# A change to a kernel

A Trainium2 kernel in raw Bass. Each change is traced through the code before it is run; then its result is given, and at the end why.

## The inputs

From the reference program:

~~~python
D_MODEL = 1024
BATCH = 1
SEQ = 512
DEPTH = 1
EPS = 1e-6
POOL_WINDOWS = (2, 4, 8, 16)
POOL_GROUPS = 4
POOL_WIDTH = D_MODEL // 2
POOL_GROUP_DIM = POOL_WIDTH // POOL_GROUPS
DN_HEADS = 8
DN_HEAD_DIM = 128
DN_WIDTH = DN_HEADS * DN_HEAD_DIM
CONV_WIDTH = 4
CHUNK = 64
PEER_HEADS = 8
N_KEYS = 128
N_EXPERTS = N_KEYS * N_KEYS
PEER_TOPK = 16
PEER_HALF = 128
PEER_QUERY_DIM = 2 * PEER_HALF
PEER_BLOCK = 64
SPLIT_POINTS = (
    POOL_WIDTH,
    POOL_WIDTH + 3 * DN_WIDTH,
    POOL_WIDTH + 4 * DN_WIDTH,
    POOL_WIDTH + 4 * DN_WIDTH + DN_HEADS,
    POOL_WIDTH + 4 * DN_WIDTH + 2 * DN_HEADS,
    POOL_WIDTH + 4 * DN_WIDTH + 2 * DN_HEADS + D_MODEL,
)
IN_COLS = POOL_WIDTH + 4 * DN_WIDTH + 2 * DN_HEADS + 2 * D_MODEL
HEAD_DIM = 64
NSA_HEADS = 8
NSA_KV_HEADS = 2
SWA_HEADS = 8
SWA_KV_HEADS = 2
CMP_BLOCK = 32
CMP_STRIDE = 16
CMP_HIDDEN = 256
SLC_BLOCK = 64
N_SELECT = 16
NSA_WINDOW = 512
SWA_WINDOW = 128
Q_BLOCK = 128
RMS_EPS = 1e-6
NEG = -1e30
def setup_inputs(seed=0):
    out = dict(first_inputs(seed))
    for name, value in second_inputs(seed + 1).items():
        if name != "x":
            out[name + "_2"] = value
    return out
def setup_inputs(seed=0):
    import zlib
    import numpy as np
    out = dict(_drawn_inputs(seed))
    spreads = {}
    factors = {'b_ada_2': 4.03, 'g_post_2': 2.67, 'pe_cmp_k_2': 64.0, 'pe_cmp_v_2': 8.0}
    for name, (base, spread) in spreads.items():
        noise = np.random.default_rng([zlib.crc32(name.encode()), seed]).standard_normal(out[name].shape)
        drawn = base * np.exp(spread * noise) if base else spread * noise
        out[name] = __import__('jax').numpy.asarray(drawn.astype(out[name].dtype))
    for name, factor in factors.items():
        out[name] = (out[name] * factor).astype(out[name].dtype)
    return out
~~~

## The kernel

This version passes the check below. Parts that the changes do not touch are left out, as marked.

~~~python
import numpy as np
import concourse.bass as bass
from concourse import mybir
from contextlib import ExitStack
D = 1024
S = 512
P = 128
KT = D // P
TT = S // P
HEADS = 8
HD = 128
TOPK = 16
RING = 8
EPS = 1e-6
# ... lines 15 to 20 stand in the diff
CONST = {}
_at = 0
for _n, _w in (("ident", P), ("ones", P), ("upper", P), ("iota", P), ("strict", P), ("block", LEVELS * P),
# ... lines 24 to 43 left out
N_STREAM = _at
class Steps:
    def __init__(self, sem, names):
# ... lines 47 to 57 stand in the diff
        def sem(name):
            return ctx.enter_context(nc.semaphore(name))
        consts = sb("consts", N_CONST)
        params = sb("params", N_PARAM)
        acts_at = -(-nc.sbuf_base // 32) * 32
        acts = sb("acts", 2 * KT * S)
# ... lines 64 to 67 left out
        work_at = -(-nc.sbuf_base // 32) * 32
        work = sb("work", 31600)
        ps = ctx.enter_context(nc.psum_tensor("ps", [P, 8, 512], f32))
# ... lines 71 to 76 left out
        ident, ones, upper, iota = (const(n) for n in ("ident", "ones", "upper", "iota"))
        def view(base, at, *dims):
            n = int(np.prod(dims))
            assert at + n <= base.shape[1], (at, dims)
            v = base[:, at:at + n]
            if len(dims) == 1:
                return v
            names = "abcd"[:len(dims)]
            return v.rearrange(f"p ({' '.join(names)}) -> p {' '.join(names)}", **dict(zip(names, dims)))
# ... lines 86 to 90 left out
        XT = view(acts, 0, KT, S)
        XN = view(acts, KT * S, KT, S)
# ... lines 93 to 132 left out
        TOP, POS, PF = r2.take(TT, 8, TOPK), r2.take(TT, 8, TOPK), r2.take(2, TT, 8, TOPK)
        SEL, EQ = r2.take(2, TT, 128), r2.take(2, 2048)
        GSUM = r2.take(TT, 8)
        TR = Region(work, 31600 - 1536)
        I1T, I2T, GTT = TR.take(S), TR.take(S), TR.take(S)
        r3 = Region(work)
        ONE_A, ONE_B = r3.take(16, P), r3.take(16, P)
        ADA_PART = (0, 32)
        ADA_ROWS = view(work, 0, 16 * P)
        GB = r3.take(2, EXPERTS_A, BLOCK_T)
        def split_at(name, base, at, *dims):
# ... lines 144 to 153 stand in the diff
        X_LO, RING_LO = split_at("xn_lo", acts_at, KT * S, KT, S), split_at("ring_lo", ring_at, 0, RING, 1024)
        X_HI1, W_HI1 = split_at("xn_hi_1", acts_at, 0, KT, S), split_at("w_hi_1", work_at, IN_HI, 2, 1024)
        BA_HI, BA_LO = split_at("ba_hi", work_at, IN_HI + 2048, KT * 16), split_at("ba_lo", work_at, IN_HI + 2176, KT * 16)
        r5 = Region(work)
        QA, ZZ, GT2, KD = r5.take(8, S), r5.take(8, S), r5.take(16, S), r5.take(3, 2, S)
        at2 = r5.at
        SQ1 = view(work, 0, KT, S)
        Z_HI, Z_LO = split_at("delta_hi", work_at, 0, KT, S), split_at("delta_lo", work_at, 24 * S, KT, S)
        M_HI1, W_HID = split_at("merged_hi_1", work_at, 8 * S, KT, S), split_at("w_hi_d", work_at, 16 * S, 2, 1024)
        O_HI, O_LO = split_at("attn_hi", work_at, 8 * S, 8, S), split_at("attn_lo", work_at, 0, 8, S)
        M_HI2 = split_at("merged_hi_2", work_at, at2, KT, S)
        W_HI3 = split_at("w_hi_3", work_at, at2 + 3 * TT * S, 2, 1024)
        KK, XC = r5.take(5, S), r5.take(2, 2, S)
        X_HI2, W_HI2 = split_at("xn_hi_2", work_at, r5.at, KT, S), split_at("w_hi_2", work_at, r5.at + KT * S, 2, 1024)
# ... lines 168 to 200 left out
        sc_done, sc_ready, topk_done, cand_ready = (sem(n) for n in (
            "sc_done", "sc_ready", "topk_done", "cand_ready"))
        cand_used, eq_ready, eq_mul, sel_ready = sem("cand_used"), sem("eq_ready"), sem("eq_mul"), sem("sel_ready")
        i1f_ready = sem("i1f_ready")
        gd_ready, ge_ready, gate_ready = sem("gd_ready"), sem("ge_ready"), sem("gate_ready")
        turned, turned_read = sem("turned"), sem("turned_read")
        onehot_a, onehot_b, gated_a = sem("onehot_a"), sem("onehot_b"), sem("gated_a")
        ada_rows, ada_turned = sem("ada_rows"), sem("ada_turned")
# ... lines 209 to 214 stand in the diff
        norm_part, xn_hi, xn_lo = sem("norm_part"), sem("xn_hi"), sem("xn_lo")
        tile_hi, tile_lo, ba_hi, ba_lo = sem("tile_hi"), sem("tile_lo"), sem("ba_hi"), sem("ba_lo")
        dup_done, xc_ready, cb_ready = sem("dup_done"), sem("xc_ready"), sem("cb_ready")
# ... lines 218 to 242 left out
        def nth(base, later):
            return base[0] if later is None else later * base[1] + base[0]
# ... lines 245 to 253 left out
        def _(sp):
            sp.wait_ge(x_part[3], 16)
            for s in range(RING):
                sp.dma_start(ring[:, s, :], stream[s, :, :]).then_inc(w_loaded[s], 16)
# ... lines 258 to 263 left out
            for n in range(RING * (loops + 1), N_STREAM):
                sp.wait_ge(tile_done, n - RING + 1)
                sp.dma_start(ring[:, n % RING, :], stream[n, :, :]).then_inc(w_loaded[n % RING], 16)
        @block.gpsimd
        def _(pool):
# ... lines 269 to 277 left out
            for g in range(4):
                pool.wait_ge(bank_free[g], 1)
                src = XA[:, g, :]
                for x in range(g + 1):
                    dst = pool_tmp[:, x % 2, :]
# ... lines 283 to 290 left out
            own = [0, 0]
            for r in range(HEADS // 2):
                def each(fn, steps=1):
                    for p in range(2):
                        if own[p]:
                            pool.wait_ge(dG[p].sem, own[p])
# ... lines 297 to 324 left out
            for d in range(KT):
                pool.wait_ge(bank_free[d % 4], (60 + d) // 4 + 1)
                g_.tensor_tensor(XN[:, d, :], GT[:, d, :], GT[:, 8 + d, :], ALU.add).then_inc(merged, 1)
            for h in range(8):
# ... lines 329 to 332 left out
                g_.tensor_tensor(CAND[:, :, 0:64].rearrange("p c (a b) -> p c a b", a=4),
                                 over(a[:, :, 0:4], 3, 16), over(b, 2, 4), ALU.add)
                g_.tensor_tensor(CAND[:, :, 64:112].rearrange("p c (a b) -> p c a b", a=12),
                                 over(a[:, :, 4:16], 3, 4), over(b[:, :, 0:4], 2, 12), ALU.add).then_inc(cand_ready, 1)
            pool.wait_ge(i1f_ready, 1)
            for x in range(8):
                c, z = divmod(x, 2)
                pool.wait_ge(eq_ready, x + 1)
# ... lines 341 to 347 stand in the diff
                    g_.tensor_tensor(rows, rows, over(GTT[:, ds(j * 16 + u, 4)], 2, P), ALU.mult)\
                        .then_inc(gated_a, 1)
            def load(g, par):
# ... lines 351 to 365 stand in the diff
                src = KK[g * 64:(g + 1) * 64, :, :]
                pool.dma_start(XC[0:64, :, g, :], src[:, 0:2, :]).then_inc(xc_ready, 16)
                pool.dma_start(XC[64:128, :, g, 0:S - 1], src[:, 0:2, 1:S]).then_inc(xc_ready, 16)
# ... lines 369 to 379 left out
            for d in range(KT):
                pool.wait_ge(bank_free[(137 + d) % 4], (137 + d) // 4 + 1)
                g_.tensor_tensor(XN[:, d, :], GT2[:, d, :], GT2[:, 8 + d, :], ALU.add).then_inc(merged, 1)
            pool.wait_ge(dup_done, 64)
        @block.scalar
        def _(act):
# ... lines 386 to 392 left out
            def tile_high(n0, t, dst, i=None):
# ... lines 394 to 397 left out
                nc.scalar.activation(dst[:, t % 2, :], ring[:, n % RING, :], ACT.Copy).then_inc(tile_hi, 1)
            def x_high(k, src, dst):
                nc.scalar.activation(dst[:, k, :], src[:, k, :], ACT.Copy).then_inc(xn_hi, 1)
            def square(k, src, dst):
                nc.scalar.activation(dst[:, k, :], src[:, k, :], ACT.Square).then_inc(norm_sq, 1)
# ... lines 403 to 405 left out
            for q in range(4):
                act.dma_start(view(acts, q * 2 * S, 2 * S), x_in[:, q * 2 * S:(q + 1) * 2 * S]).then_inc(x_part[q], 16)
            act.dma_start(params[:, :], params_in).then_inc(par_loaded, 16)
            act.dma_start(consts[:, :], consts_in).then_inc(par_loaded, 16)
# ... lines 410 to 415 left out
            nc.scalar.activation(BA_HI, param("w_ba"), ACT.Copy).then_inc(ba_hi, 1)
# ... lines 417 to 421 left out
            for m in range(4):
                act.wait_ge(tile_done, m + 1)
                tile_high(0, m + 2, W_HI1)
                take(m, XA[:, m, 16:], ACT.Copy).then_inc(bank_free[m % 4], 1)
            def raw_of(y, i=None):
# ... lines 427 to 430 left out
                take(4 + y, RAW[:, y % 2, 3:], ACT.Copy).then_inc(bank_free[y % 4], 1)
# ... lines 432 to 469 left out
            own = [0, 0]
# ... lines 471 to 474 left out
            for r in range(HEADS // 2):
                def each(fn, steps=1):
                    for p in range(2):
                        if own[p]:
                            act.wait_ge(dA[p].sem, own[p])
# ... lines 480 to 490 left out
                def ktok(p, h, s, b):
                    act.wait_ge(dT[p].sem, dT[p].done(r, "turn"))
                    nc.scalar.activation(four(s.kt), ps[:, b, :], ACT.Copy).then_inc(dA[p].sem, 1)
# ... lines 494 to 500 left out
                def lts(p, h, s, b):
                    act.wait_ge(dT[p].sem, dT[p].done(r, "lt"))
                    nc.scalar.activation(four(s.df), ps[:, b + 1, :], ACT.Copy).then_inc(dA[p].sem, 1)
# ... lines 504 to 509 left out
                for l in range(1, LEVELS):
                    def x(p, h, s, b):
                        act.wait_ge(dT[p].sem, dT[p].done(r, f"x{l}"))
                        nc.scalar.activation(four(s.x), ps[:, b, :], ACT.Copy).then_inc(dA[p].sem, 1)
                    each(x)
                for c in range(TT):
                    def vn(p, h, s, b):
                        act.wait_ge(dT[p].sem, dT[p].done(r, f"v{c}"))
                        nc.scalar.activation(s.vn, ps[:, b + 1, 0:P], ACT.Copy).then_inc(dA[p].sem, 1)
                    each(vn)
                def osq(p, h, s, b):
                    act.wait_ge(dV[p].sem, dV[p].done(r, f"o{TT - 1}"))
                    for c in range(TT):
                        last = nc.scalar.activation(s.x[:, c, :], s.t[:, c, :], ACT.Square,
                                                    accum_out=s.oss[:, c:c + 1])
# ... lines 525 to 530 left out
            act.dma_start(view(acts, 0, KT * S), x_in).then_inc(x_loaded, 16)
# ... lines 532 to 535 left out
            for t in range(DN_TILES):
# ... lines 537 to 542 left out
                else:
                    d = t - KT
                    act.wait_ge(bank_free[d % 4], (68 + d) // 4 + 1)
                    square(d, XT, SQ1)
            act.dma_start(keys.rearrange("p a b -> p (a b)"), keys_in).then_inc(keys_loaded, 16)
            root(1)
            for hz in range(17):
                if hz < 16:
                    act.wait_ge(tile_done, STREAM["query"] + hz + 1)
                    take(76 + hz, QP[:, hz, :], ACT.Copy).then_inc(bank_free[hz % 4], 1)
                if hz:
                    q = hz - 1
                    act.wait_ge(sc_done, q + 1)
                    if q >= 2:
# ... lines 557 to 562 stand in the diff
            nc.scalar.activation(zero_exp[:, 0:1], ea[:, 0:1], ACT.Copy).then_inc(gate_out, 4)
            nc.scalar.activation(zero_exp[:, 1:2], ea[:, 0:1], ACT.Copy).then_inc(gate_written[0], 16)
# ... lines 565 to 574 stand in the diff
                        for q in range(4):
                            act.wait_ge(token_mm, cc * (32 * 4) + j * 16 + (par * 64 + 4 * (q + 1) + 16))
                            nc.scalar.activation(
                                GB[:, par, :, ds(j * 16 + 4 * q, 4)],
                                ps[:, 4 + q, :].rearrange("p (t i) -> p i t", t=4), ACT.Copy)\
                                .then_inc(gate_out, 1)
                    act.wait_ge(gate_out, cc * 32 + (16 * (par + 1) + 4))
                    act.dma_start(gate_dram[ds(cc * 2 + par, 1), :, :, :].rearrange("o p i t -> p (o i t)"),
                                  GB[:, par, :, :].rearrange("p i t -> p (i t)")).then_inc(gate_written[par], 16)
            act.wait_ge(tile_done, STREAM["ada"] + 24)
            for p0, n in zip(ADA_PART, (16, 8)):
                last = nc.scalar.activation(ADA_ROWS[p0:p0 + 1, 0:n * P],
                                            ps[p0:p0 + 1, 0:n // 4, :].rearrange("p b n -> p (b n)"), ACT.Copy)
            last.then_inc(ada_rows, 1)
            act.wait_ge(x_lo, 1)
            e0 = STREAM["experts"]
            def high(n, dst, freed, i):
                act.wait_ge(w_loaded[n % RING], nth((16 * (n // RING + 1), 32), i))
                if freed is not None:
                    act.wait_ge(tile_done, nth((freed + 1, 16), i))
                nc.scalar.activation(dst, ring[:, n % RING, :], ACT.Copy).then_inc(split_hi, 1)
            def high_down(g, e, i=None):
                n = down_tile(g, e)
                freed = n - 2 if e >= 2 else (down_tile(g - 1, e + 2) if g else None)
                high(n, DH[:, e % 2, :], freed, i)
            def high_up(g, e, i=None):
                n = e0 + 8 * g + 8 + e if g < 31 else e0 + 252 + e
                high(n, UH[:, e, :], n - 8 if 0 < g < 31 else (n - 4 if g == 31 else None), i)
            def acts_of(g, e, i=None):
# ... lines 604 to 613 stand in the diff
                for e in range(GROUP):
                    high_up(g, e, i)
                    if e < 2:
                        high_down(g + 1, e + 2, i)
                    acts_of(g + 1, e, i)
                if g < 30:
                    for e in range(2):
                        high_down(g + 2, e, i)
            for e in range(2):
                high_down(0, e)
            for e in range(GROUP):
                if e < 2:
                    high_down(0, e + 2)
                acts_of(0, e)
            for e in range(2):
                high_down(1, e)
# ... lines 630 to 641 stand in the diff
            root(2)
            for k in range(KT):
                act.wait_ge(final_part, k + 1)
                square(k, XT, XN)
# ... lines 646 to 649 left out
            for k in range(KT):
                act.wait_ge(norm_part, KT + k + 1)
                x_high(k, XN, X_HI2)
# ... lines 653 to 663 left out
            for u in range(5):
                act.wait_ge(tile_done, n0 + 33 + u)
                tile_high(n0, 34 + u, W_HI2)
                take(124 + u, KK[:, u, :], ACT.Copy).then_inc(bank_free[u % 4], 1)
# ... lines 668 to 682 left out
            def exps(u):
                kind, h = UNITS[u]
                par = u % 3
# ... lines 686 to 688 left out
                for i in range(TT):
                    w, _ = key_cols(kind, i)
                    last = nc.scalar.activation(SS[:, par, i, 0:w], SS[:, par, i, 0:w], ACT.Exp,
                                                bias=nm[:, par, i:i + 1], scale=NSA_SCALE,
                                                accum_out=den[:, par, i:i + 1])
                last.then_inc(at_exp, 1)
            def copies(u):
                kind, h = UNITS[u]
                par = u % 2
# ... lines 698 to 722 left out
            for t in range(OUT_TILES):
# ... lines 724 to 730 left out
                if t >= 8:
                    take(145 + t - 8, ZZ[:, t - 8, :], ACT.Copy).then_inc(bank_free[(145 + t - 8) % 4], 1)
# ... lines 733 to 736 left out
            act.dma_start(out, view(acts, 0, KT * S)).then_inc(out_written, 16)
            act.wait_ge(out_written, 16)
        @block.vector
        def _(dve):
# ... lines 741 to 759 left out
            def tile_low(n0, t, hi, i=None):
                n = n0 + t
                dve.wait_ge(tile_hi, nth((SPLIT_BEFORE[n0] + t + 1, 8), i))
                v.tensor_tensor(RING_LO[:, n % RING, :], ring[:, n % RING, :], hi[:, t % 2, :].bitcast(f32),
                                ALU.subtract).then_inc(tile_lo, 1)
            def x_low(j, k, src, hi, lo):
                dve.wait_ge(xn_hi, 8 * j + k + 1)
                v.tensor_tensor(lo[:, k, :], src[:, k, :], hi[:, k, :].bitcast(f32), ALU.subtract).then_inc(xn_lo, 1)
# ... lines 768 to 771 left out
            v.memset(zero_w, 0.0).then_inc(acc_done, 8)
            dve.wait_ge(par_loaded, 32)
            dve.wait_ge(acc_done, 8)
# ... lines 775 to 780 left out
            v.tensor_tensor(BA_LO, param("w_ba"), BA_HI.bitcast(f32), ALU.subtract).then_inc(ba_lo, 1)
# ... lines 782 to 814 left out
            own = [0, 0]
# ... lines 816 to 818 left out
            for r in range(HEADS // 2):
                def each(fn, steps=1):
                    for p in range(2):
                        if own[p]:
                            dve.wait_ge(dV[p].sem, own[p])
# ... lines 824 to 857 left out
                def level0(p, h, s, b):
                    dve.wait_ge(dA[p].sem, dA[p].done(r, "lts"))
                    link(v.tensor_tensor(s.tt, s.df, over(const("block")[:, 0:P], 1, TT), ALU.mult))
                    v.tensor_tensor(s.tt, over(ident, 1, TT), s.tt, ALU.subtract).then_inc(dV[p].sem, 1)
# ... lines 862 to 881 left out
                for c in range(TT):
                    def r_(p, h, s, b):
                        dve.wait_ge(dT[p].sem, dT[p].done(r, f"pq{c}"))
                        v.scalar_tensor_tensor(s.r, ps[:, b, 0:P], nbeg[:, c, h:h + 1], s.vb[:, c, :],
                                               ALU.mult, ALU.add).then_inc(dV[p].sem, 1)
                    def so(p, h, s, b):
# ... lines 888 to 893 left out
                        if c < TT - 1:
                            dve.wait_ge(dV[p].sem, dV[p].done(r, f"s{c - 1}"))
                            v.scalar_tensor_tensor(s.state, s.state, s.egl[:, c:c + 1], ps[:, b + 1, 2 * P:3 * P],
                                                   ALU.mult, ALU.add).then_inc(dV[p].sem, 1)
                        link(v.tensor_scalar(s.t[:, c, :], ps[:, b, P:2 * P], egc[:, c, h:h + 1], None, ALU.mult))
                        v.tensor_tensor(s.t[:, c, :], s.t[:, c, :], o, ALU.add).then_inc(dV[p].sem, 1)
# ... lines 900 to 902 left out
                def dg(p, h, s, b):
                    dve.wait_ge(dA[p].sem, dA[p].done(r, "oroot"))
                    link(v.reciprocal(s.ors, s.ors))
                    v.tensor_tensor(s.lk, over(ident, 1, TT), over(s.ors, 2, P), ALU.mult).then_inc(dV[p].sem, 1)
# ... lines 907 to 923 left out
            for d in range(KT):
# ... lines 925 to 927 left out
                v.tensor_tensor(XT[:, d, :], XT[:, d, :], ps[:, d % 4, :], ALU.add).then_inc(bank_free[d % 4], 1)
            for b in range(4):
                dve.wait_ge(bank_free[b], 19)
            norm(1, XT, XN, param("ffn_norm_w")).then_inc(norm_done, 1)
# ... lines 932 to 951 left out
            for q in range(16):
                dve.wait_ge(sc_ready, q + 1)
# ... lines 954 to 981 left out
            for x in range(8):
# ... lines 983 to 986 left out
                v.tensor_reduce(SEL[:, z, c, :], EQ[:, x % 2, :].rearrange("p (n j) -> p n j", j=16),
                                AX.X, ALU.add).then_inc(sel_ready, 1)
            dve.wait_ge(ge_ready, 1)
# ... lines 990 to 997 stand in the diff
                        v.tensor_tensor(one[:, u:u + 4, :], over(iota, 1, 4), over(key[:, ds(j * 16 + u, 4)], 2, P),
                                        ALU.is_equal).then_inc(ready, 1)
            e0 = STREAM["experts"]
            def low(index, n, hi, lo, i):
                dve.wait_ge(split_hi, nth((index + 1, 16), i))
                v.tensor_tensor(lo, ring[:, n % RING, :], hi.bitcast(f32), ALU.subtract).then_inc(split_lo, 1)
            def low_down(g, e, i=None):
                n = down_tile(g, e)
                low(e if g == 0 else 8 * (g - 1) + SPLIT_D[e], n, DH[:, e % 2, :], DL[:, e % 2, :], i)
            def low_up(g, e, i=None):
                n = e0 + 8 * g + 8 + e if g < 31 else e0 + 252 + e
                low(8 * g + SPLIT_U[e] if g < 31 else 252 + e, n, UH[:, e, :], UL[:, e, :], i)
            def weigh(g, e, i=None):
                if e == 0:
                    dve.wait_ge(gate_loaded[g % 2], nth((16 * (g // 2 + 1), 16), i))
                dve.wait_ge(gelu_done, nth((4 * g + e + 1, 8), i))
                ge = GE[:, e % 2, :]
                v.tensor_tensor(ge.rearrange("p (c t) -> p c t", t=BLOCK_T), ge.rearrange("p (c t) -> p c t", t=BLOCK_T),
                                GG[:, g % 2, :, e, :], ALU.mult).then_inc(prod_done, 1)
# ... lines 1017 to 1023 stand in the diff
                        dve.wait_ge(y_done, nth((7 * g + d + 1, 14), i))
# ... lines 1025 to 1032 stand in the diff
                        low_down(g + 1, e + 2, i)
                    weigh(g + 1, e, i)
# ... lines 1035 to 1049 stand in the diff
            for bank, a, b in ((6, 0, 16), (7, 16, 24)):
# ... lines 1051 to 1063 stand in the diff
            link(norm(3, XT, XN, g_eff))
            for k in range(KT):
                v.tensor_scalar(XN[:, k, :], XN[:, k, :], mod[:, k:k + 1], None, ALU.add).then_inc(norm_part, 1)
# ... lines 1067 to 1069 left out
            for k in range(KT):
                x_low(X_IN2, k, XN, X_HI2, X_LO)
            with dve.Fori(0, 4) as i:
# ... lines 1073 to 1084 left out
            def scale(u):
                kind, h = UNITS[u]
                par = u % 3
# ... lines 1088 to 1106 left out
                if kind == "swa":
                    link(v.tensor_scalar(mx[:, par, :], mx[:, par, :], NSA_SCALE, param("sinks")[:, h:h + 1],
                                         ALU.mult, ALU.max))
                    v.tensor_scalar(nm[:, par, :], mx[:, par, :], -1.0, None, ALU.mult).then_inc(at_scaled, 1)
                else:
                    v.tensor_scalar(nm[:, par, :], mx[:, par, :], -NSA_SCALE, None, ALU.mult).then_inc(at_scaled, 1)
            def factors(u):
                kind, h = UNITS[u]
                par = u % 3
                dve.wait_ge(at_exp, u + 1)
                if kind == "swa":
                    link(v.tensor_tensor(den[:, par, :], den[:, par, :], esink[:, par, :], ALU.add))
                    v.reciprocal(fac[:, par, :], den[:, par, :]).then_inc(at_fac, 1)
# ... lines 1120 to 1124 left out
                v.tensor_tensor(fac[:, par, :], fac[:, par, :], gn[:, :, b], ALU.mult).then_inc(at_fac, 1)
# ... lines 1126 to 1169 left out
        def _(pe):
# ... lines 1171 to 1181 left out
            def three(o, wh, wl, xh, xl, first, last):
                mm(o, wh, xh, first, False)
                mm(o, wh, xl, False, False)
                return mm(o, wl, xh, False, last)
            def project_split(n0, t, m, j, wh, x, i=None):
                s = (n0 + t) % RING
                pe.wait_ge(tile_lo, nth((SPLIT_BEFORE[n0] + t + 1, 8), i))
                if m >= 4:
                    pe.wait_ge(bank_free[m % 4], m // 4 if i is None else i * 2 + m // 4)
                for k in range(KT):
                    if i is None:
                        pe.wait_ge(xn_lo, 8 * j + k + 1)
                    ks = slice(k * P, (k + 1) * P)
# ... lines 1195 to 1205 left out
            def project_half_split(n0, t, m, k0):
                s = (n0 + t) % RING
                pe.wait_ge(tile_lo, SPLIT_BEFORE[n0] + t + 1)
                for o in range(2):
                    pe.wait_ge(bank_free[(m + o) % 4], (m + o) // 4)
                    for k in range(4):
                        pe.wait_ge(xn_lo, 8 * X_ATTN + k0 + k + 1)
                        ks = slice(o * 512 + k * P, o * 512 + (k + 1) * P)
# ... lines 1214 to 1240 left out
            for c in range(TT):
                cs = slice(c * P, (c + 1) * P)
                for k in range(KT):
                    ks = slice(k * 16, (k + 1) * 16)
# ... lines 1245 to 1334 left out
            for hz in range(17):
                if hz < 16:
                    project(STREAM["query"] + hz, 76 + hz, XN)
                if hz:
                    q = hz - 1
                    pe.wait_ge(bank_free[(76 + q) % 4], (76 + q) // 4 + 1)
                    if q >= 4:
                        pe.wait_ge(sc_ready, q - 3)
# ... lines 1343 to 1355 stand in the diff
            def gate_tokens(j):
                for u in range(16):
                    if u % 4 == 0:
                        pe.wait_ge(gate_out, j * 4 + (u // 4 + 1))
                        pe.wait_ge(gated_a, j * 4 + (u // 4 + 1))
                        pe.wait_ge(onehot_b, j * 4 + (u // 4 + 1))
                    mm(ps[:, 4 + u // 4, (u % 4) * P:(u % 4 + 1) * P], ONE_B[:, u, :], ONE_A[:, u, :])\
                        .then_inc(token_mm, 1)
            for b in range(4):
                pe.wait_ge(bank_free[b], 23)
            for t in range(24):
                w = weights(STREAM["ada"] + t)
                p0 = ADA_PART[t // 16]
                for k in range(KT):
                    last = mm(ps[p0:p0 + 1, t // 4 % 4, (t % 4) * P:(t % 4 + 1) * P], param("c")[:, k:k + 1],
# ... lines 1371 to 1378 stand in the diff
                    if g or e >= 2:
# ... lines 1380 to 1386 stand in the diff
                pe.wait_ge(split_lo, nth((8 * g + SPLIT_U[3] + 1 if g < 31 else 256, 16), i))
                pe.wait_ge(w_done, nth((4 * g + 4, 8), i))
                for d in range(KT):
# ... lines 1390 to 1396 stand in the diff
                    if d < KT - 1:
                        last.then_inc(y_done, 1)
            hidden(0)
# ... lines 1400 to 1404 left out
            with pe.Fori(0, 15) as i:
                for g in range(2):
                    hidden(g + 1, i)
# ... lines 1408 to 1413 stand in the diff
            n0 = STREAM["w_in_2"]
            for t in range(5):
                project_split(n0, t, 92 + t, X_IN2, W_HI2, (X_HI2, X_LO))
            with pe.Fori(0, 4) as i:
# ... lines 1418 to 1482 left out
            def values(u):
                kind, h = UNITS[u]
                par, p0, t = u % 2, 64 * (h % 2), h // 2 + (4 if kind == "swa" else 0)
# ... lines 1486 to 1550 left out
def lay_out(inputs):
    a = {k: np.asarray(v) for k, v in inputs.items()}
    one = {k: v[0] for k, v in a.items()}
# ... lines 1554 to 1563 left out
    stream = np.concatenate([
# ... lines 1565 to 1573 left out
    params = {
# ... lines 1575 to 1580 left out
        "c": by_feature(one["c_2"]), "b_ada": by_feature(one["b_ada_2"]),
        "g_pre": by_feature(one["g_pre_2"]), "g_post": by_feature(one["g_post_2"]),
        "sinks": rows(one["sinks_2"]),
        "pe_k": one["pe_cmp_k_2"].reshape(16, P).T, "pe_v": one["pe_cmp_v_2"].reshape(16, P).T,
        "pool_w": one["pool_w"].transpose(1, 0, 2).reshape(P, 512),
        "w_ba": w[:, 4608:4624].reshape(KT, P, 16).transpose(1, 0, 2).reshape(P, 128),
        "w_cmp_k2": one["w_cmp_k2_2"].reshape(2, P, 64).transpose(1, 0, 2).reshape(P, 128),
        "w_cmp_v2": one["w_cmp_v2_2"].reshape(2, P, 64).transpose(1, 0, 2).reshape(P, 128),
    }
    both = np.stack([one["peer_keys_1"], one["peer_keys_2"]], axis=1)
    return {
        "x_in": one["x"].T.reshape(KT, P, S).transpose(1, 0, 2).reshape(P, KT * S),
        "stream": stream,
# ... lines 1594 to 1599 stand in the diff
    from concourse.bass_utils import run_bass_kernel_spmd
    nc = bacc.Bacc("TRN2", target_bir_lowering=False, num_devices=1)
    arrays = {k: np.ascontiguousarray(v) for k, v in lay_out(inputs).items()}
    aps = [nc.dram_tensor("dram_" + k, v.shape, mybir.dt.float32, kind="ExternalInput").ap() for k, v in arrays.items()]
    out = nc.dram_tensor("dram_out", [P, KT * S], mybir.dt.float32, kind="ExternalOutput").ap()
    program(nc, *aps, out)
    got = run_bass_kernel_spmd(nc, [{"dram_" + k: v for k, v in arrays.items()}], core_ids=[0]).results[0]["dram_out"]
    return got.reshape(P, KT, S).transpose(2, 1, 0).reshape(1, S, D)
~~~

## The check

Each version is built for the chip and then run in the instruction-level simulator with its race detector on. The run must end, and the outputs must be finite and agree with the reference within bounds. A version can fail by a data race, a semaphore race, a deadlock, NaN or inf, wrong values, a read of memory that it has not written, or a refusal by the build. The simulator fills memory that was never written with NaN and refuses most reads of bytes that still belong to an earlier tile.

## Change 1, to the kernel above

~~~diff
--- before.py
+++ after.py
@@ -15,6 +15,12 @@
 EXPERTS_A = 128
 GROUP = 4
 BLOCK_T = 64
+ND = 384
+CD = ND // BLOCK_T
+TD = ND // P
+LOOK = TD
+ROWS = 4
+PRE = 16
 NC_CMP = 31
 NSA_SCALE = 0.125
 LEVELS = 7
@@ -47,11 +53,11 @@
         self.sem, self.names = sem, names
     def done(self, rnd, name):
         return rnd * len(self.names) + self.names.index(name) + 1
-def program(nc, x_in, stream, params_in, consts_in, keys_in, out):
+def program(nc, x_in, stream, params_in, consts_in, keys_in, down_rows, up_rows, out):
     f32, u32 = mybir.dt.float32, mybir.dt.uint32
     ALU, ACT, AX = mybir.AluOpType, mybir.ActivationFunctionType, mybir.AxisListType
     ds = bass.ds
-    gate_dram = nc.dram_tensor("gate_matrix", [S // BLOCK_T, P, EXPERTS_A, BLOCK_T], f32).ap()
+    gate_dram = nc.dram_tensor("gate_matrix", [CD, P, EXPERTS_A, BLOCK_T], f32).ap()
     with ExitStack() as ctx:
         def sb(name, cols, dt=f32):
             return ctx.enter_context(nc.sbuf_tensor(name, [P, cols], dt))
@@ -144,10 +150,15 @@
             t = nc.alloc_sbuf_tensor_at(name, [P, int(np.prod(dims))], mybir.dt.float32r, offset=base + 4 * at)
             return view(t, 0, *dims)
         UH, UL = split_at("up_hi", work_at, 0, GROUP, 1024), split_at("up_lo", work_at, 4096, GROUP, 1024)
-        WH, WL = (split_at("act_hi", work_at, 8192, 2, GROUP, S), split_at("act_lo", work_at, 12288, 2, GROUP, S))
-        GG = view(work, 16384, 2, 8, GROUP, BLOCK_T)
-        XH, XL = split_at("x_hi", work_at, 20480, KT, S), split_at("x_lo", work_at, 24576, KT, S)
-        GE = view(work, 28672, 2, S)
+        WH, WL = (split_at("act_hi", work_at, 8192, 2, GROUP, ND), split_at("act_lo", work_at, 11264, 2, GROUP, ND))
+        GG = view(work, 14336, 2, CD, GROUP, BLOCK_T)
+        GE = view(work, 17408, 2, ND)
+        XH, XL = split_at("x_hi", work_at, 20480, KT, ND), split_at("x_lo", work_at, 23552, KT, ND)
+        XTOK, YTOK = view(work, 26624, 1024), view(work, 26624, 1024)
+        RIDX = view(work, 27648, P).bitcast(u32)
+        GATE_L, HID_L, W_L = view(work, 27776, P), view(work, 27904, P), view(work, 28032, P)
+        ROW_AT = (18176, 19200, 28160, 29184)
+        ROW = [view(work, at, 1024) for at in ROW_AT]
         DH, DL = split_at("down_hi", acts_at, KT * S, 2, 1024), split_at("down_lo", acts_at, KT * S + 2048, 2, 1024)
         assert SIDE == 48 * S
         assert max(r2.at, r3.at) <= 31600 - 1536
@@ -209,6 +220,11 @@
         token_mm, gate_out = sem("token_mm"), sem("gate_out")
         gate_written = [sem(f"gate_written_{p}") for p in range(2)]
         gate_loaded = [sem(f"gate_loaded_{p}") for p in range(2)]
+        row_loaded = [sem(f"row_loaded_{b}") for b in range(ROWS)]
+        row_used, ridx_ready = sem("row_used"), sem("ridx_ready")
+        x_turned, xtok_ready, gate_kept = sem("x_turned"), sem("xtok_ready"), sem("gate_kept")
+        hid_l_ready, gelu_l_done, w_l_ready = sem("hid_l_ready"), sem("gelu_l_done"), sem("w_l_ready")
+        ytok_ready, y_turned, y_added = sem("ytok_ready"), sem("y_turned"), sem("y_added")
         gelu_done, w_done, y_done, acc_done = sem("gelu_done"), sem("w_done"), sem("y_done"), sem("acc_done")
         x_hi, x_lo, split_hi, split_lo, prod_done = (sem(n) for n in ("x_hi", "x_lo", "split_hi", "split_lo", "prod_done"))
         w_hi = sem("w_hi")
@@ -341,7 +357,7 @@
                 e = EQ[:, x % 2, :].rearrange("p (h k j) -> p h k j", h=8, k=16)
                 idx = I1F[:, c, :, :].rearrange("p (h z) j -> p h z j", z=2)[:, :, z, :]
                 g_.tensor_tensor(e, e, over(idx, 2, 16), ALU.mult).then_inc(eq_mul, 1)
-            with pool.Fori(0, S // 16) as j:
+            with pool.Fori(0, ND // 16) as j:
                 for u in range(0, 16, 4):
                     pool.wait_ge(onehot_a, j * 4 + (u // 4 + 1))
                     rows = ONE_A[:, u:u + 4, :]
@@ -351,15 +367,28 @@
                 pool.dma_start(GG[:, par, :, :, :].rearrange("p c e t -> p c (e t)"),
                                gate_dram[:, :, ds(g * GROUP, GROUP), :].rearrange("c p e t -> p c (e t)"))\
                     .then_inc(gate_loaded[par], 16)
+            def look(n):
+                if n >= ROWS:
+                    pool.wait_ge(row_used, n - ROWS + 1)
+                table = down_rows if n < P else up_rows
+                pool.indirect_dma_start(ROW[n % ROWS], None, table,
+                                        bass.IndirectOffsetOnAxis(ap=RIDX[:, n % P:n % P + 1], axis=0))\
+                    .then_inc(row_loaded[n % ROWS], 16)
             for par in range(2):
-                pool.wait_ge(gate_written[par], 16 * (S // BLOCK_T // 2) + 16)
+                pool.wait_ge(gate_written[par], 16 * (CD // 2) + 16)
             load(0, 0)
+            pool.wait_ge(ridx_ready, 1)
+            for n in range(ROWS):
+                look(n)
             load(1, 1)
-            with pool.Fori(0, 15) as i:
-                pool.wait_ge(w_done, i * 8 + 4)
-                load(i * 2 + 2, 0)
-                pool.wait_ge(w_done, i * 8 + 8)
-                load(i * 2 + 3, 1)
+            for n in range(ROWS, PRE + ROWS):
+                look(n)
+            for g in range(30):
+                pool.wait_ge(w_done, 4 * g + 4)
+                load(g + 2, g % 2)
+                for n in range(PRE + ROWS + 8 * g, PRE + ROWS + 8 * g + 8):
+                    if n < 2 * P:
+                        look(n)
             for m in range(124, 129):
                 pool.wait_ge(bank_free[m % 4], m // 4 + 1)
             for g in range(2):
@@ -557,6 +586,9 @@
                         act.wait_ge(topk_done, q - 1)
                     nc.scalar.activation(SC[:, q % 2, :, :].rearrange("p c t -> p (c t)"), ps[:, 4 + q % 4, :],
                                          ACT.Copy).then_inc(sc_ready, 1)
+            for x in range(2):
+                act.wait_ge(x_turned, x + 1)
+                nc.scalar.activation(XTOK[:, x * 512:(x + 1) * 512], ps[:, 6 + x, :], ACT.Copy).then_inc(xtok_ready, 1)
             act.wait_ge(gd_ready, 1)
             nc.scalar.activation(TOP.rearrange("p c h k -> p (c h k)"), view(CAND_FLAT, 0, 512), ACT.Exp)\
                 .then_inc(ge_ready, 1)
@@ -565,10 +597,10 @@
             nc.scalar.activation(zero_exp[:, 2:3], ea[:, 0:1], ACT.Copy).then_inc(gate_written[1], 16)
             for n, dst in enumerate((I1T, I2T, GTT)):
                 act.wait_ge(turned, n + 1)
-                nc.scalar.activation(dst, ps[:, 4 + n, :], ACT.Copy).then_inc(turned_read, 1)
-            nc.scalar.activation(XH.rearrange("p k t -> p (k t)"), view(acts, KT * S, KT * S), ACT.Copy)\
+                nc.scalar.activation(dst[:, 0:ND], ps[:, 4 + n, 0:ND], ACT.Copy).then_inc(turned_read, 1)
+            nc.scalar.activation(XH, XN[:, :, 0:ND], ACT.Copy)\
                 .then_inc(x_hi, 1)
-            with act.Fori(0, S // BLOCK_T // 2) as cc:
+            with act.Fori(0, CD // 2) as cc:
                 for par in range(2):
                     act.wait_ge(gate_written[par], cc * 16 + 16)
                     with act.Fori(0, BLOCK_T // 16) as j:
@@ -604,10 +636,10 @@
                 act.wait_ge(tile_done, nth((down_tile(g, e) + 1, 16), i))
                 if g or e >= 2:
                     act.wait_ge(w_done, nth((4 * g + e - 1, 8), i))
-                nc.scalar.activation(GE[:, e % 2, :], ps[:, e % 2, :], ACT.Gelu).then_inc(gelu_done, 1)
+                nc.scalar.activation(GE[:, e % 2, :], ps[:, e % 2, 0:ND], ACT.Gelu).then_inc(gelu_done, 1)
                 if g == 0 and e == 0:
                     for par in range(2):
-                        act.wait_ge(gate_written[par], 16 * (S // BLOCK_T // 2) + 16)
+                        act.wait_ge(gate_written[par], 16 * (CD // 2) + 16)
                 act.wait_ge(prod_done, nth((4 * g + e + 1, 8), i))
                 nc.scalar.activation(WH[:, g % 2, e, :], GE[:, e % 2, :], ACT.Copy).then_inc(w_hi, 1)
             def step(g, i=None):
@@ -630,12 +662,18 @@
             act.wait_ge(ada_turned, 1)
             step(0)
             step(1)
-            with act.Fori(1, 15) as i:
+            with act.Fori(1, 7) as i:
+                for g in range(2, 4):
+                    step(g, i - 1)
+            act.wait_ge(hid_l_ready, 1)
+            nc.scalar.activation(W_L, HID_L, ACT.Gelu).then_inc(gelu_l_done, 1)
+            with act.Fori(7, 15) as i:
                 for g in range(2, 4):
                     step(g, i - 1)
             step(30)
             for e in range(GROUP):
                 high_up(31, e)
+            act.wait_ge(y_added, 1)
             for d in range(KT):
                 act.wait_ge(acc_done, 8 * 32 + d + 1)
                 square(d, XT, XN)
@@ -990,8 +1028,12 @@
             link(v.tensor_reduce(GSUM, TOP, AX.X, ALU.add))
             link(v.reciprocal(GSUM, GSUM))
             v.tensor_tensor(TOP, TOP, over(GSUM, 3, TOPK), ALU.mult).then_inc(gate_ready, 1)
+            v.scalar_tensor_tensor(RIDX, SEL[:, 0, LOOK, :], float(P), SEL[:, 1, LOOK, :], ALU.mult, ALU.add)\
+                .then_inc(ridx_ready, 1)
+            dve.wait_ge(gate_ready, 1)
+            v.tensor_copy(GATE_L, TOP[:, LOOK, :, :].rearrange("p h k -> p (h k)")).then_inc(gate_kept, 1)
             dve.wait_ge(turned_read, 3)
-            with dve.Fori(0, S // 16) as j:
+            with dve.Fori(0, ND // 16) as j:
                 for u in range(0, 16, 4):
                     dve.wait_ge(token_mm, j * 16 + (u + 4))
                     for one, key, ready in ((ONE_A, I1T, onehot_a), (ONE_B, I2T, onehot_b)):
@@ -1017,7 +1059,19 @@
                 dve.wait_ge(w_hi, nth((4 * g + e + 1, 8), i))
                 v.tensor_tensor(WL[:, g % 2, e, :], ge, WH[:, g % 2, e, :].bitcast(f32), ALU.subtract)\
                     .then_inc(w_done, 1)
-            def accumulate(g, i=None):
+            def down_row(n, i=None):
+                col = n if i is None else i * 16 + n
+                dve.wait_ge(row_loaded[n % ROWS], nth((16 * (n // ROWS + 1), 64), i))
+                v.scalar_tensor_tensor(ROW[n % ROWS], ROW[n % ROWS], 1.0, XTOK, ALU.mult, ALU.mult,
+                                       accum_out=HID_L[:, ds(col, 1)]).then_inc(row_used, 1)
+            def up_row(n, i=None):
+                col = n if i is None else i * 16 + n
+                m = n + P
+                dve.wait_ge(row_loaded[n % ROWS], nth((16 * (m // ROWS + 1), 64), i))
+                dve.wait_ge(row_used, nth((m, 16), i))
+                v.scalar_tensor_tensor(YTOK, ROW[n % ROWS], W_L[:, ds(col, 1)], YTOK, ALU.mult, ALU.add)\
+                    .then_inc(row_used, 1)
+            def accumulate(g, i=None, row=None, at=0):
                 n = e0 + 8 * g + 8 if g < 31 else e0 + 252
                 for d in range(KT):
                     if d < KT - 1:
@@ -1025,8 +1079,10 @@
                     else:
                         dve.wait_ge(tile_done, nth((n + 4, 16), i))
                     dve.wait_ge(acc_done, nth((8 * g + d + 1, 16), i))
-                    v.tensor_tensor(XT[:, d, :], XT[:, d, :], ps[:, 2 + d % 4, :], ALU.add).then_inc(acc_done, 1)
-            def step(g, i=None):
+                    v.tensor_tensor(XT[:, d, 0:ND], XT[:, d, 0:ND], ps[:, 2 + d % 4, 0:ND], ALU.add).then_inc(acc_done, 1)
+                    if row:
+                        row(at + d, i)
+            def step(g, i=None, row=None, at=0):
                 for e in range(GROUP):
                     low_up(g, e, i)
                     if e < 2:
@@ -1035,15 +1091,18 @@
                 if g < 30:
                     for e in range(2):
                         low_down(g + 2, e, i)
-                accumulate(g, i)
+                accumulate(g, i, row, at)
             dve.wait_ge(x_hi, 1)
-            v.tensor_tensor(XL, XN, XH.bitcast(f32), ALU.subtract).then_inc(x_lo, 1)
+            v.tensor_tensor(XL, XN[:, :, 0:ND], XH.bitcast(f32), ALU.subtract).then_inc(x_lo, 1)
             for e in range(2):
                 low_down(0, e)
+            dve.wait_ge(xtok_ready, 2)
             for e in range(GROUP):
                 if e < 2:
                     low_down(0, e + 2)
                 weigh(0, e)
+                for n in range(PRE // GROUP):
+                    down_row(e * (PRE // GROUP) + n)
             for e in range(2):
                 low_down(1, e)
             dve.wait_ge(ada_turned, 1)
@@ -1051,13 +1110,27 @@
                 last = v.tensor_tensor(mod[:, a:b], ps[:, bank, a:b], param("b_ada")[:, a:b], ALU.add)
             link(last)
             link(v.scalar_tensor_tensor(g_eff, mod[:, 8:16], 1.0, param("g_pre"), ALU.add, ALU.mult))
-            with dve.Fori(0, 15) as i:
+            with dve.Fori(0, 7) as i:
                 for g in range(2):
-                    step(g, i)
+                    step(g, i, down_row, PRE + 8 * g)
+            dve.wait_ge(row_used, P)
+            v.memset(YTOK, 0.0).then_inc(hid_l_ready, 1)
+            dve.wait_ge(gelu_l_done, 1)
+            v.tensor_tensor(W_L, W_L, GATE_L, ALU.mult).then_inc(w_l_ready, 1)
+            dve.wait_ge(w_l_ready, 1)
+            with dve.Fori(7, 15) as i:
+                for g in range(2):
+                    step(g, i, up_row, 8 * g - 7 * 16)
             step(30)
             for e in range(GROUP):
                 low_up(31, e)
+            for x in range(2):
+                dve.wait_ge(y_turned, x + 1)
+                own = XT[:, 4 * x:4 * x + 4, ND:S]
+                last = v.tensor_tensor(own, own, ps[:, x, :].rearrange("p (k t) -> p k t", k=4), ALU.add)
+            last.then_inc(y_added, 1)
             accumulate(31)
+            dve.wait_ge(y_added, 1)
             dve.wait_ge(acc_done, 8 * 32 + 8)
             norm(2, XT, XT, param("final_norm_w"), final_part)
             dve.wait_ge(final_part, KT)
@@ -1343,13 +1416,19 @@
                     for c in range(TT):
                         last = mm(ps[:, 4 + q % 4, c * P:(c + 1) * P], QP[:, q, c * P:(c + 1) * P], keys[:, q, :])
                     last.then_inc(sc_done, 1)
+            for x in range(2):
+                pe.wait_ge(sc_ready, 16)
+                for k in range(4):
+                    last = nc.tensor.transpose(ps[:, 6 + x, k * P:(k + 1) * P], XN[:, 4 * x + k, ND:S], ident)
+                last.then_inc(x_turned, 1)
             for z, bank in ((0, 4), (1, 5)):
-                for c in range(TT):
+                for c in range(TD):
                     pe.wait_ge(sel_ready, 8)
                     last = nc.tensor.transpose(ps[:, bank, c * P:(c + 1) * P], SEL[:, z, c, :], ident)
                 last.then_inc(turned, 1)
             pe.wait_ge(gate_ready, 1)
-            for c in range(TT):
+            pe.wait_ge(xtok_ready, 2)
+            for c in range(TD):
                 last = nc.tensor.transpose(ps[:, 6, c * P:(c + 1) * P], TOP[:, c, :, :].rearrange("p h k -> p (h k)"), ident)
             last.then_inc(turned, 1)
             pe.wait_ge(turned_read, 3)
@@ -1371,8 +1450,6 @@
                               w[:, k * P:(k + 1) * P], k == 0, k == KT - 1)
                 last.then_inc(tile_done, 1)
                 gate_tokens(t)
-            with pe.Fori(24, S // 16) as j:
-                gate_tokens(j)
             def hidden(g, i=None):
                 for e in range(GROUP):
                     pe.wait_ge(split_lo, nth((8 * (g - 1) + SPLIT_D[e] + 1 if g else e + 1, 16), i))
@@ -1380,7 +1457,7 @@
                         pe.wait_ge(gelu_done, nth((4 * g + e - 1, 8), i))
                     for k in range(KT):
                         ks = slice(k * P, (k + 1) * P)
-                        last = three(ps[:, e % 2, :], DH[:, e % 2, ks], DL[:, e % 2, ks], XH[:, k, :], XL[:, k, :],
+                        last = three(ps[:, e % 2, 0:ND], DH[:, e % 2, ks], DL[:, e % 2, ks], XH[:, k, :], XL[:, k, :],
                                      k == 0, k == KT - 1)
                     last.then_inc(tile_done, 1)
             def expert_out(g, i=None):
@@ -1390,7 +1467,7 @@
                     pe.wait_ge(acc_done, nth((8 * g + d + 5, 16), i))
                     dd = slice(d * P, (d + 1) * P)
                     for e in range(GROUP):
-                        last = three(ps[:, 2 + d % 4, :], UH[:, e, dd], UL[:, e, dd], WH[:, g % 2, e, :],
+                        last = three(ps[:, 2 + d % 4, 0:ND], UH[:, e, dd], UL[:, e, dd], WH[:, g % 2, e, :],
                                      WL[:, g % 2, e, :], e == 0, e == GROUP - 1)
                         if d == KT - 1:
                             last.then_inc(tile_done, 1)
@@ -1408,6 +1485,12 @@
                     expert_out(g, i)
             hidden(31)
             expert_out(30)
+            pe.wait_ge(gelu_done, 128)
+            pe.wait_ge(row_used, 2 * P)
+            for x in range(2):
+                for k in range(4):
+                    last = nc.tensor.transpose(ps[:, x, k * P:(k + 1) * P], YTOK[:, (4 * x + k) * P:(4 * x + k + 1) * P], ident)
+                last.then_inc(y_turned, 1)
             expert_out(31)
             for j in (2, 3):
                 sum_squares(j, XN)
@@ -1594,6 +1677,7 @@
         "params": np.concatenate([params[k] for k in PARAM], axis=1),
         "consts": shape_constants(),
         "keys": both.transpose(3, 0, 1, 2).reshape(P, 2048),
+        "down_rows": one["peer_down"], "up_rows": one["peer_up"],
     }
 def kernel(**inputs):
     import concourse.bacc as bacc
~~~

### Trace

1. The diff, hunk by hunk.
 - Constants: ND=384, CD=6, TD=LOOK=3, ROWS=4, PRE=16.
 - `program` gains `down_rows` and `up_rows`; `gate_dram` shrinks to 6 blocks.
 - `work` is relaid: WH, WL, GG, GE, XH, XL, plus XTOK/YTOK, RIDX, GATE_L, HID_L, W_L and four ROW slots.
 - Fifteen semaphores are added.
 - Pool: gate loop of 24 trips, `look`, and an unrolled load loop.
 - ACT: XTOK copies, 384-wide copies, 3 gate trips, the `W_L` gelu, a wait on `y_added`.
 - DVE: RIDX, GATE_L, `down_row`, `up_row`, narrow accumulation, final add of the transposed result.
 - PE: XN transposes into banks 6 and 7, three SEL/TOP transposes, narrow matmuls, YTOK transposes into banks 0 and 1.
 - `lay_out` gains two tables.

2. Layout in columns. WH 8192..11264, WL ..14336, GG 3072 wide ..17408, GE 768 wide ..18176, ROW0 ..19200, ROW1 ..20224, XH 20480..23552, XL ..26624, XTOK ..27648, RIDX ..27776, GATE_L ..27904, HID_L ..28032, W_L ..28160, ROW2 ..29184, ROW3 ..30208. TR starts at 31600-1536=30064, so ROW3 overlaps I1T by 144 columns. Could a gather overwrite I1T early? `look(3)` follows `pool.wait_ge(gate_written[par], 16 * (CD // 2) + 16)`, value 64: 16 initial plus three DMAs each. Those follow every token matmul, hence every one-hot read of I1T. The same wait covers ROW0/ROW1 and GG over GB (4096..20480).

3. XTOK, RIDX and GATE_L are written while r2 is live. Does r2 reach 26624? The r2 allocation is mostly left out; only `<= 31600 - 1536` is printed. Similarly, RIDX and GATE_L read SEL and TOP after `gate_ready` increments, while XH waits on `turned` 3. That collides only if SEL or TOP lies in 20480..23552, again unprinted. Neither is a shown failure.

4. XTOK's PSUM path. Scores use banks 4..7. PE waits `sc_ready` 16, so ACT has evacuated all of them. Transposes fill banks 6 and 7, ACT waits `x_turned` x+1, and TOP's transpose into bank 6 waits `xtok_ready` 2. Feature tile 4x+k lands at column x*512+k*128, in order. XN is overwritten by DH only after `x_lo`, later than ACT's XTOK copies.

5. RIDX. `SEL[:, 0, LOOK, :]*128 + SEL[:, 1, LOOK, :]` takes block 3, tokens 384..511, in (h,k) order, the order GATE_L takes from TOP. The index a*128+b agrees with the one-hot use: ONE_A indexes the outer expert, ONE_B the partition within it. Is SEL read stale on the same engine? The Trainium skill's Vector page says the pipeline DRAIN does not make a same-engine read safe, but that an intervening operation or a semaphore removes the staleness. The GSUM reduce, reciprocal and multiply stand between, two under `link`. TOP has an explicit `gate_ready` wait before the GATE_L copy.

6. Gate-building counts. PE issues `gate_tokens(t)` for t=0..23, 24 blocks. Pool and DVE loop ND//16=24. ACT loops 3*2*4=24. The removed PE loop covered 24..31 only. ACT's final `gate_out` wait is 2*32+32+4=100, equal to 4+24*4.

7. Rows, first trips. Four looks, load(1,1), then looks 4..19. look(4) waits `row_used` 1. DVE's `down_row` calls after each `weigh(0,e)` consume rows 0..15, four per e. `weigh(0)` needs load(0), already queued; nothing before look 19 waits on `w_done`. At Pool g=0: w_done 4, load(2), looks 20..27, the last waiting `row_used` 24. DVE step 0 supplies rows 16..23, reaching 24; weigh(1) needs load(1), already issued. Step 1's weigh(2) needs load(2), queued before look 20. No cycle appears.

8. Rows, middle. At i=6, g=1, d=7, `at` is 24, n=31, column 6*16+31=127. Its load wait is 16*8+64*6=512, the 32nd load of slot 3. After steps 0..13, `row_used` is 16+112=128. At i=7, g=0, d=0, n=-112: slot 0, column 0, m=16, load wait 16*5+448=528, the 33rd load of slot 0; the `row_used` wait is 16+112=128. These agree.

9. Rows, last. At i=14, g=1, d=7, n=-97, column 127, m=31, load wait 128+896=1024, the 64th load. Row 255 brings `row_used` to 256. Pool at g=29 asks for 252..259, filtered to 255. Could four row buffers be overwritten? look(n) waits n-3 uses, exactly completion of row n-4. Each slot has one DMA in flight on its own semaphore, as the DMA page requires.

10. Middle handover. DVE waits `row_used` 128, memsets YTOK over XTOK, and increments `hid_l_ready`. ACT's steps 0, 1 and 2..13 end exactly there, then ACT runs Gelu of HID_L. Every HID_L column 0..127 was written by an `accum_out`. DVE waits `gelu_l_done`, multiplies by GATE_L and waits `w_l_ready` before up rows. Could PE starve? ACT step 13 has issued acts_of(14), so hidden(14) and expert_out(13) can proceed to accumulate(13). The handover closes. YTOK's chain waits `row_used` m on each add, and the memset is ordered by the round trip through ACT. `gate_kept` is never awaited, but the GATE_L read is separated by many completed DVE instructions with waits.

11. Tail. PE waits `gelu_done` 128, so banks 0 and 1 have been read for the last time by ACT's Gelu, then `row_used` 256. ACT has finished step(30) and high_up(31) before `y_added`, so low_up(31) is not held. DVE adds `ps[:, x, :]` into XT columns 384..511, disjoint from accumulate's 0:384. Square waits `y_added` and `acc_done`; norm(2) waits both. Bank 0/1 reuse follows those waits.

12. Operand legality. New DVE multiplies take SBUF inputs all starting at partition 0, so the different-quadrant hang does not arise; the final add has one PSUM input. Indirect DMA is issued from Pool with an SBUF destination and offsets taken from u32 columns. PE transposes are fp32 into PSUM, each within one bank. `accum_out` on `scalar_tensor_tensor` is a new form; the Vector page describes accumulator outputs, though not this builder's signature. The dictionary order matches the new argument list.

13. Weighing. Every printed count and handover closes. The riskiest new access is the ROW slot rewritten by the gather while DVE uses it in place, closed by `pool.wait_ge(row_used, n - ROWS + 1)`. Residual risk lies in the unprinted extent of r2 against XTOK and XH, which would be a race. The forecast is a pass.

Verdict before the run: it passes the check (chance of passing: 73 in 100).

### Result

The version failed with a data race.

~~~text
RaceCondition: Single-core race (core 0)
WRITE(x_hi_53) without proper synchronization with prior op READ(work) which is DVE instruction #1091, but this WRITE is only synchronized with DVE instructions through #1090.
Prior Instruction I-6539 : DVE TensorScalarPtr out=[dt.uint32@work_set+27648:[[31600, 128], [1, 128]]] in=[dt.float32@work_set+20352:[[31600, 128], [1, 128]], 128, dt.float32@work_set+20864:[[31600, 128], [1, 128]]] op0=AluOpType.mult reverse0=False op1=AluOpType.add reverse1=False apply_transpose=False is_tensor_scalar_addr=False is_scalar_tensor_tensor=True is_tensor_tensor_scan=False negate_second_output=False  update:S[ridx_ready]++1
Current Instruction I-2935 : ACT Activation out=[dt.float32r@x_hi_53_set:[[3072, 128], [1, 3072]]] in=[dt.float32@acts_set+4096:[[8192, 128], [512, 8], [1, 384]], 0, 1, 0] func=ActivationFunctionType.Copy  update:S[x_hi]++1
~~~

## Trying a fix

Step 3 left this open: the message puts the `SEL` read at 20864..20991, inside `XH` (20480..23552), so ACT needs `ridx_ready`. Same slip: `GE` (17408..18176) now overlaps `GB` (4096..20480), but the first Gelu precedes both final `gate_written` waits; they must come first.

~~~diff
--- before.py
+++ after.py
@@ -599,4 +599,5 @@
                 act.wait_ge(turned, n + 1)
                 nc.scalar.activation(dst[:, 0:ND], ps[:, 4 + n, 0:ND], ACT.Copy).then_inc(turned_read, 1)
+            act.wait_ge(ridx_ready, 1)
             nc.scalar.activation(XH, XN[:, :, 0:ND], ACT.Copy)\
                 .then_inc(x_hi, 1)
@@ -637,8 +638,8 @@
                 if g or e >= 2:
                     act.wait_ge(w_done, nth((4 * g + e - 1, 8), i))
-                nc.scalar.activation(GE[:, e % 2, :], ps[:, e % 2, 0:ND], ACT.Gelu).then_inc(gelu_done, 1)
                 if g == 0 and e == 0:
                     for par in range(2):
                         act.wait_ge(gate_written[par], 16 * (CD // 2) + 16)
+                nc.scalar.activation(GE[:, e % 2, :], ps[:, e % 2, 0:ND], ACT.Gelu).then_inc(gelu_done, 1)
                 act.wait_ge(prod_done, nth((4 * g + e + 1, 8), i))
                 nc.scalar.activation(WH[:, g % 2, e, :], GE[:, e % 2, :], ACT.Copy).then_inc(w_hi, 1)
~~~

`ridx_ready` orders both `SEL` reads before `XH`, and its DVE producer depends on nothing later on ACT. Waiting for 64 on each `gate_written` before the first Gelu orders the `GB` reads before `GE`; those DMAs are already issued, so neither wait adds a cycle. No counts or space change. The remaining risk is a fault hidden behind this early stop, in the row gathers, the accumulator output or the tail, which have not been reached. Chance of passing: 77 in 100.

The patched version passed the check.

The pass confirms that both waits together satisfy the check; the patched version was not run on a chip. ACT's wait on `ridx_ready` cures the reported race. The `GE` hunk was not tested alone, and its span for `GB` is a guess at left-out lines: it needs contiguous takes in `Region`. The patch gives up the overlap of the first Gelu with unfinished gate stores. `GE` needs only the `par` 1 wait there.

## Why change 1 failed

A semaphore covers only what its producer had finished or waited for at the increment. `turned` reaches 3 through `gate_ready`, which the TOP multiply raises just before the `RIDX` instruction, so ACT had no word of that later read. Before the change the last readers of `SEL` were PE's transposes, which `turned` does cover.

For `GE` the rule is that the bytes the last gate store reads stay taken here until its completion count arrives. If takes are contiguous, `GE` moved into the `par` 1 half of `GB`, while the wait for the last store still stood after the first Gelu. Before the change `GE` began at 28672, past `GB`. No run showed this race by itself.

A chip has the same unordered access to `SEL`, and the Trainium skill's overview page calls unsynchronised access a real hazard. `RIDX` needs only to finish before three PE transposes and an ACT copy, so harm is possible but unlikely (not run).

The trace in hindsight. Step 3 raised the right question, then closed it as "Neither is a shown failure". The missing order was in print: `ridx_ready` goes to Pool alone, and no ACT wait before XH covers `RIDX`. Step 13's "Every printed count and handover closes" was therefore false: the handover of SEL's bytes to XH had no wait.

Step 2 missed a likely second race. It cleared ROW and GG over GB but not `GE = view(work, 17408, 2, ND)`, though `acts_of` prints the Gelu into GE ahead of `act.wait_ge(gate_written[par], 16 * (CD // 2) + 16)`. The failing run stopped before it could show this.

To carry over. When a change adds a read of a scratch region after the increment that formerly marked its last use, check that the next write to those bytes is ordered after the new read. When a buffer moves onto bytes a DMA still reads, check that its first write is ordered after that read.
